# A change to a kernel

A Trainium2 kernel in Tile. Each change is traced through the code before it is run; then its result is given, and at the end why.

## The inputs

From the reference program:

~~~python
D_MODEL = 1024
BATCH = 1
SEQ = 512
DEPTH = 2
MIX_WIDTH = D_MODEL
PLE_DIM = 256
QBLOCK = 128
EPS = 1e-6
W_A = MIX_WIDTH // 4
POOL_WINDOWS = (2, 4, 8, 16)
N_POOL_GROUPS = 4
POOL_GC = W_A // N_POOL_GROUPS
W_B = MIX_WIDTH - W_A
DV_B = 128
H_B = W_B // DV_B
DK_B = DV_B // 2
B_ROT = DK_B // 4
ROPE_THETA = 500000.0
W_C = MIX_WIDTH // 2
DV_C = 128
H_C = W_C // DV_C
D_NOPE = 128
D_ROPE = 64
DQK_C = D_NOPE + D_ROPE
Q_LORA = 256
KV_LORA = 128
MLA_THETA = 10000.0
W_D = MIX_WIDTH - W_C
DK_D = 128
DV_D = 128
H_D = W_D // DV_D
CONV_K = 4
CHUNK = 64
CONV_CH = H_D * (2 * DK_D + DV_D)
EVEN_WIDTHS = (W_A, W_A, 2 * H_B * DK_B, 2 * H_B * DK_B, H_B * DV_B, W_B)
ODD_WIDTHS = (Q_LORA, KV_LORA, D_ROPE, W_C, CONV_CH, H_D, H_D, W_D)
N_MIXERS = 2
N_META = 16
BLOCK = 128
NEG_INF = -1e30
FOX_HEADS = 16
FOX_HEAD_DIM = D_MODEL // FOX_HEADS
FOX_IN = 3 * D_MODEL + FOX_HEADS
FOX_FORGET_BIAS = 2.0
HG_HEADS = 8
HG_KEY_DIM = 128
HG_VAL_DIM = D_MODEL // HG_HEADS
TOP_K = 2
def setup_inputs(seed=0):
    out = dict(first_inputs(seed))
    for name, value in second_inputs(seed + 1).items():
        if name != "x":
            out[name + "_2"] = value
    return out
def setup_inputs(seed=0):
    import zlib
    import numpy as np
    out = dict(_drawn_inputs(seed))
    spreads = {}
    factors = {'ev_pool_scale': 7.374,
     'ev_q_norm': 5.483,
     'ev_k_norm': 5.06,
     'ev_subln': 4.211,
     'od_q_a_norm': 8.0,
     'od_kv_a_norm': 8.0,
     'od_q_norm': 8.0,
     'od_k_norm': 8.0,
     'od_a_log': 2.766,
     'od_o_norm': 7.001,
     'meta_tokens_2': 3.446,
     'fox_norm_2': 6.846,
     'fox_b_f_2': 4.09,
     'fox_q_norm_2': 6.543,
     'fox_k_norm_2': 8.0,
     'hg_norm_2': 5.93,
     'hg_b_f_2': 29.049,
     'hg_lb_logits_2': 4.099,
     'hg_o_norm_2': 8.0,
     'moe_norm_2': 3.715,
     'moe_b_grp_2': 8.0,
     'moe_b_rt_2': 5.928}
    for name, (base, spread) in spreads.items():
        noise = np.random.default_rng([zlib.crc32(name.encode()), seed]).standard_normal(out[name].shape)
        drawn = base * np.exp(spread * noise) if base else spread * noise
        out[name] = jnp.asarray(drawn.astype(out[name].dtype))
    for name, factor in factors.items():
        out[name] = (out[name] * factor).astype(out[name].dtype)
    return out
~~~

## The kernel

This version passes the check below. Parts that the changes do not touch are left out, as marked.

~~~python
import math
from contextlib import ExitStack, contextmanager
import numpy as np
import concourse.bass as bass
import concourse.tile as tile
from concourse import mybir
from concourse._compat import with_exitstack
F32 = mybir.dt.float32
F32R = mybir.dt.float32r
BF = mybir.dt.bfloat16
I32 = mybir.dt.int32
AF = mybir.ActivationFunctionType
ALU = mybir.AluOpType
AX = mybir.AxisListType
PSUM = bass.MemoryType.PSUM
EPS = 1e-6
NEG = -1.0e30
P = 128
D = 1024
def bc(ap, shape):
    return ap.to_broadcast(shape)
class Kern:
    def __init__(self, ctx, tc, A, out):
        self.ctx, self.tc, self.nc, self.A, self.out = ctx, tc, tc.nc, A, out
# ... lines 25 to 31 stand in the diff
    def pool(self, name, bufs=1, **kw):
        return self.tc.tile_pool(name=name, bufs=bufs, reuse_waits="tile", **kw)
    def consts(self):
        nc, c = self.nc, self.const
        with self.pool("ctmp", 1) as t, self.pool("cps", 2, space=PSUM) as ps:
            io = t.tile([P, P], F32, name="io")
            nc.gpsimd.iota(io, pattern=[[1, P]], base=0, channel_multiplier=-1, allow_small_or_imprecise_dtypes=True)
            self.ident = c.tile([P, P], F32, name="ident")
            nc.vector.tensor_scalar(self.ident, io, 0.0, None, op0=ALU.is_equal)
            self.identb = c.tile([P, P], BF, name="identb")
            nc.vector.tensor_copy(self.identb, self.ident)
            self.maskU = c.tile([P, P], BF, name="maskU")
# ... lines 44 to 94 left out
        nc, A = self.nc, self.A
# ... lines 96 to 148 left out
    def rstd(self, pool, ss, n, name, eps=EPS):
# ... lines 150 to 155 left out
        for _ in range(3):
# ... lines 157 to 163 left out
    def split(self, hi, lo, src, hi_eng="act", lo_eng="pool"):
# ... lines 165 to 174 left out
        at = 0
# ... lines 176 to 181 left out
        per = min(nk, self.wcols // nw)
        sub = max(1, 1024 // nw)
        for k0 in range(0, nk, per):
# ... lines 185 to 196 left out
    def proj_tm(self, xh, xl, toks, W, n0, nw, evac, K=D, tile_outer=False):
        nc = self.nc
        nk = K // P
        def step(o, k, wh, wl, t0, tw):
            nc.tensor.matmul(o, xh[:, k, t0:t0 + tw], wh, start=(k == 0), stop=False)
            nc.tensor.matmul(o, xh[:, k, t0:t0 + tw], wl, start=False, stop=False)
            nc.tensor.matmul(o, xl[:, k, t0:t0 + tw], wh, start=False, stop=(k == nk - 1))
        if tile_outer:
            ws = list(self.w_stream(W, K, n0, nw))
            for i, (t0, tw) in enumerate(toks):
                ps = self.psmm.tile([P, 512], F32, name="mm")
                for k, wh, wl in ws:
                    step(ps[:tw, :nw], k, wh, wl, t0, tw)
                evac(i, ps[:tw, :nw])
            return
        ps = [self.psmm.tile([P, 512], F32, name="mm") for _ in toks]
        for k, wh, wl in self.w_stream(W, K, n0, nw):
            for i, (t0, tw) in enumerate(toks):
                step(ps[i][:tw, :nw], k, wh, wl, t0, tw)
        for i, (t0, tw) in enumerate(toks):
            evac(i, ps[i][:tw, :nw])
    def proj_fm(self, xh, xl, cuts, W, n0, nw, evac, K=D):
        nc = self.nc
        nk = K // P
        fs = [(f, min(P, nw - f)) for f in range(0, nw, P)]
        if not isinstance(cuts[0], list):
            cuts = [cuts] * len(fs)
        ps = [[self.psmm.tile([P, 512], F32, name="mm") for _ in cuts[a]] for a in range(len(fs))]
        for k, wh, wl in self.w_stream(W, K, n0, nw):
            for a, (f, fw) in enumerate(fs):
                for b, (t0, tw) in enumerate(cuts[a]):
                    o = ps[a][b][:fw, :tw]
                    nc.tensor.matmul(o, wh[:, f:f + fw], xh[:, k, t0:t0 + tw], start=(k == 0), stop=False)
                    nc.tensor.matmul(o, wh[:, f:f + fw], xl[:, k, t0:t0 + tw], start=False, stop=False)
                    nc.tensor.matmul(o, wl[:, f:f + fw], xh[:, k, t0:t0 + tw], start=False, stop=(k == nk - 1))
        for a, (f, fw) in enumerate(fs):
            for b, (t0, tw) in enumerate(cuts[a]):
                evac(a, b, ps[a][b][:fw, :tw])
    def to_fm(self, pool, src, nk, gain, xh, xl, tag, meta=None, kout=0, pst=None):
# ... lines 236 to 240 left out
            pt = pst.tile([P, 512], F32, name="tp")
# ... lines 242 to 246 left out
            pm = pst.tile([P, 512], F32, name="tp")
# ... lines 248 to 252 left out
    def evac_split(self, ps, hi, lo, g=None):
        nc = self.nc
        if g is None:
            nc.scalar.activation(hi, ps, AF.Copy)
            nc.vector.tensor_sub(lo, ps, hi.bitcast(F32))
        else:
            nc.scalar.activation(hi, ps, AF.Copy, scale=g)
            nc.vector.scalar_tensor_tensor(lo, ps, g, hi.bitcast(F32), op0=ALU.mult, op1=ALU.subtract)
    def norm_fm(self, pool, gname, xh, xl, tag, meta=False):
        nc = self.nc
        ss = pool.tile([P, 5], F32, name=tag + "ss")
# ... lines 264 to 345 left out
        cc, s2, half = self.rope[which]
# ... lines 347 to 353 left out
    def attn_scores_exp(self, pool, mms, n, tag, sums, bufs=3):
# ... lines 355 to 359 left out
        nm = pool.tile([P, 1], F32, name=tag + "nm", bufs=4)
# ... lines 361 to 365 left out
        nc, A, tc = self.nc, self.A, self.tc
        W = A["ev_w_in"][0]
        toks = [(i * P, P) for i in range(4)]
# ... lines 369 to 378 left out
            xh = xp.tile([P, 8, 512], F32R, name="xh")
            xl = xp.tile([P, 8, 512], F32R, name="xl")
# ... lines 381 to 401 left out
            og = sc.tile([P, 4, 6, 128], F32, name="og")
# ... lines 403 to 407 left out
                        def ev(i, ps):
                            if i % 2:
                                nc.scalar.activation(zf[:, i], ps, AF.Copy)
                            else:
                                nc.vector.tensor_copy(zf[:, i], ps)
                        self.proj_tm(xh, xl, toks, W, 512 + 768 * which + 384 * grp, 384, ev)
                        sq = wk.tile([P, 4, 6, 64], F32, name="sq", bufs=1)
                        ss = wk.tile([P, 4, 6], F32, name="ss")
# ... lines 416 to 426 left out
                            pt = self.pstp.tile([P, 512], F32, name="tp")
# ... lines 428 to 438 left out
                        def ev(i, ps):
                            if i % 2:
                                nc.scalar.activation(vt[i], ps, AF.Copy)
                            else:
                                nc.vector.tensor_copy(vt[i], ps)
# ... lines 444 to 449 left out
                            sm = wk.tile([P, 2], F32, name="sm", bufs=4)
# ... lines 451 to 462 left out
                            pt = self.pstp.tile([P, 512], F32, name="tp")
                            for j in range(i + 1):
                                nc.tensor.transpose(pt[:, j * P:(j + 1) * P], a[:, j * P:(j + 1) * P], self.ident)
                            aT = wk.tile([P, 512], F32, name="aT")
# ... lines 467 to 488 left out
                            t = wk.tile([P, 384], F32, name="gt", bufs=3)
# ... lines 490 to 537 left out
                    mh, ml = xp.tile([P, 8, 512], F32R, name="xh"), xp.tile([P, 8, 512], F32R, name="xl")
                    for a in range(2):
                        pa = self.psmm.tile([P, 512], F32, name="mm")
# ... lines 541 to 545 left out
                        pt = self.pstp.tile([P, 512], F32, name="tp")
# ... lines 547 to 561 left out
    def ple_proj(self, li, pool):
        nc, A = self.nc, self.A
        toks = [(i * P, P) for i in range(4)]
        pp = pool.tile([P, 4, D], F32, name="pp")
        wsp = getattr(self, "wsp", None)
        with self.pool("p_k", 1) as wk, self.pool("p_w", 2) as self.wsp:
# ... lines 568 to 575 left out
            for n0 in range(0, D, 512):
                def ev(i, ps):
                    nc.scalar.activation(pp[:, i, n0:n0 + 512], ps, AF.Copy, scale=0.5)
                self.proj_tm(pth, ptl, toks, A["ple_w_proj"][li], n0, 512, ev, K=256)
        self.wsp = wsp
        return pp
    def odd_layer(self):
        nc, A, tc = self.nc, self.A, self.tc
        W = A["od_w_in"][0]
        toks = [(i * P, P) for i in range(4)]
        alt = lambda i, dst, src: (nc.scalar.activation(dst, src, AF.Copy) if i % 2 else nc.vector.tensor_copy(dst, src))
        with ExitStack() as es:
            po = lambda name, bufs=1, **kw: es.enter_context(self.pool(name, bufs, **kw))
            sc = po("o_sc")
            keep = ExitStack()
# ... lines 591 to 597 stand in the diff
            xp = ro("o_x", 1, side="right")
            self.wsp = ro("o_wsp", 2, side="right")
            self.psmm = ro("o_mm", 4, space=PSUM)
            self.pstp = ro("o_tp", 2, space=PSUM)
            self.pss = ro("o_s", 1, space=PSUM)
            self.psn = ro("o_n1", 1, space=PSUM)
            xh = xp.tile([P, 8, 512], F32R, name="xh")
            xl = xp.tile([P, 8, 512], F32R, name="xl")
# ... lines 606 to 608 left out
            gn = sc.tile([P, 1], F32, name="o_gn")
# ... lines 610 to 623 left out
            cqh, cql = kp.tile([P, 2, 512], F32R, name="cqh"), kp.tile([P, 2, 512], F32R, name="cql")
            ckh, ckl = kp.tile([P, 1, 512], F32R, name="ckh"), kp.tile([P, 1, 512], F32R, name="ckl")
            self.lvl = self.level_masks(kp, 6, True, F32)
            kr = kp.tile([P, 4, 1, 64], F32, name="kr")
            ss1 = kp.tile([P, 4, 3], F32, name="ss1")
            with self.pool("o_p1", 2) as wk:
# ... lines 630 to 635 left out
                    sq = wk.tile([P, 512], F32, name="sq1")
# ... lines 637 to 652 left out
                    t = wk.tile([P, 512], F32, name="sq1")
# ... lines 654 to 656 left out
                    t = wk.tile([P, 512], F32, name="sq1")
                    nc.scalar.activation(t, ps, AF.Tanh, scale=0.5)
                    nc.vector.scalar_tensor_tensor(cg[a], t, 1.0, ps, op0=ALU.add, op1=ALU.mult)
                def conv(c):
                    def ev_c(a, b, ps):
                        f = 4 * c + a
                        x = wk.tile([P, 515], F32, name="cx", bufs=4)
                        nc.gpsimd.memset(x[:, 0:3], 0.0)
                        alt(1, x[:, 3:], ps)
                        y = (qT, kT, vT)[c][:, a]
                        nc.vector.tensor_scalar(y, x[:, 0:512], self.col("conv", f), None, op0=ALU.mult)
                        for j in range(1, 4):
                            nc.vector.scalar_tensor_tensor(y, x[:, j:j + 512], self.col("conv", 12 * j + f), y,
                                                           op0=ALU.mult, op1=ALU.add)
                        t = wk.tile([P, 512], F32, name="sq1")
                        self.silu2(y, t)
                    self.proj_fm(xh, xl, [(0, 512)], W, 960 + 512 * c, 512, ev_c)
# ... lines 674 to 689 stand in the diff
                nc.vector.tensor_scalar(n2[:, :, 1], n2[:, :, 1], 4.0 * EPS, None, op0=ALU.add)
                self.l2 = self.rstd(kp, n2, 1.0, "l2", eps=0.0)
            rs_.close()
            mx = ExitStack()
            mo = lambda name, bufs=1, **kw: mx.enter_context(self.pool(name, bufs, **kw))
            self.wraw, self.wcols, self.wsp = raw1, 768, wsp1
            self.psmm = self.pss = mo("o_mm1", 3, space=PSUM)
            self.stag = "mm"
            self.pstp = mo("o_tp1", 1, space=PSUM)
# ... lines 699 to 707 stand in the diff
            self.raw_pool(es, "o_raw2", 4)
            xp = po("o_x2", 1, side="right")
            self.wsp = po("o_wsp2", 4, side="right")
            self.psmm = po("o_mm2", 4, space=PSUM)
            self.pstp = po("o_tp2", 2, space=PSUM)
            pp = self.ple_proj(1, po("o_pp"))
            mh, ml = xp.tile([P, 8, 512], F32R, name="xh"), xp.tile([P, 8, 512], F32R, name="xl")
            for h in range(4):
                self.split(mh[:, h, :], ml[:, h, :], cg[h], lo_eng="dve")
            self.to_fm(sc, [od[:, i].rearrange("p a b -> p (a b)") for i in range(4)], 4, lambda k: on2, mh, ml, "of", kout=4)
# ... lines 718 to 724 stand in the diff
        qn = [wk.tile([P, 512], F32, name=f"qn{h}") for h in range(2)]
        kn = [wk.tile([P, 512], F32, name=f"kn{h}") for h in range(2)]
        qr = wk.tile([P, 512], F32, name="qr")
        krT = wk.tile([P, 512], F32, name="krT")
        vt = wk.tile([P, 4, 2, P], F32, name="vt", bufs=2)
        for which in range(2):
            w = (192, P)[which]
            z = wk.tile([P, 4, 2, 192], F32, name="zq", bufs=2)[:, :, :, 0:w]
            def ev(i, ps):
                if which == 0:
                    alt(i, z[:, i], ps.rearrange("p (a b) -> p a b", a=2))
                else:
                    pv = ps.rearrange("p (h a b) -> p h a b", h=2, a=2)
                    alt(i, z[:, i], pv[:, :, 0, :])
                    alt(i + 1, vt[:, i], pv[:, :, 1, :])
# ... lines 740 to 760 left out
            for a in range(3):
                pt = self.pstp.tile([P, 512], F32, name="tp")
                for i in range(4):
                    src = z[:, i, a, 0:P] if a < 2 else ro[:, i].rearrange("p a b -> p (a b)")
                    nc.tensor.transpose(pt[:, i * P:(i + 1) * P], src, self.ident)
                if which == 0 and a < 2:
# ... lines 767 to 772 stand in the diff
            for i in range(4):
                n = P * (i + 1)
                sm = wk.tile([P, 1], F32, name="sm", bufs=2)
# ... lines 776 to 781 left out
                pt = self.pstp.tile([P, 512], F32, name="tp")
                for j in range(i + 1):
                    nc.tensor.transpose(pt[:, j * P:(j + 1) * P], p[:, j * P:(j + 1) * P], self.ident)
                aT = wk.tile([P, 512], F32, name="aT", bufs=2)
# ... lines 786 to 794 left out
        T = lambda name: kp.tile([P, 4, 4], F32, name=name)
        W = lambda name: wk.tile([P, 4, 4], F32, name=name, bufs=1)
# ... lines 797 to 818 left out
    def delta(self, wk, qT, kT, vT, od, dg):
# ... lines 820 to 822 left out
        T = lambda name: wk.tile([P, 4, 4], F32, name=name)
# ... lines 824 to 829 left out
        S = wk.tile([P, 4, P], F32, name="S")
        nc.vector.memset(S, 0.0)
        mb = lambda m: bc(m[:, None, :], [P, 4, P])
# ... lines 833 to 845 stand in the diff
            for h in range(4):
                nc.scalar.activation(gt[:, h], gt[:, h], AF.Exp, bias=ngc[:, i, h:h + 1])
                nc.scalar.activation(L[:, h], L[:, h], AF.Exp, bias=gc[:, i, h:h + 1], scale=-1.0)
            nc.gpsimd.tensor_mul(qd, qT[:, :, sl], qd)
# ... lines 850 to 854 left out
            for h in range(4):
                nc.vector.scalar_tensor_tensor(L[:, h], pkk[:, h], b2[:, i, h:h + 1], L[:, h], op0=ALU.mult, op1=ALU.mult)
            nc.vector.tensor_mul(gt, pqk, gt)
            pk, pv = PS(), PS()
            for h in range(4):
# ... lines 860 to 866 stand in the diff
            nc.vector.tensor_mul(vb, pv, cb(hb))
            X, Z = B("X", 2), B("Z", 2)
            nc.vector.scalar_tensor_tensor(X, L, -1.0, mb(self.lvl[0]), op0=ALU.mult, op1=ALU.mult)
            nc.vector.tensor_add(X, X, mb(self.ident))
            pz = PS()
            for h in range(4):
# ... lines 873 to 879 stand in the diff
                    nc.tensor.matmul(py[:, h], M[:, h], Z[:, h], start=True, stop=True)
                Y = B("Y", 2)
                nc.scalar.activation(Y, py, AF.Copy)
# ... lines 883 to 885 left out
                if lv < 5:
# ... lines 887 to 889 left out
                    nc.vector.tensor_sub(X, X, px)
                nc.vector.tensor_sub(Z, Z, pd)
            pu, pw = PS(), PS()
            for h in range(4):
# ... lines 894 to 902 stand in the diff
                for h in range(4):
                    nc.tensor.matmul(pws[r, h], Wt[:, h, r], S[:, h], start=True, stop=True)
                vn = B("vn")
                nc.vector.tensor_sub(vn[r], U[r], pws[r])
                po_ = PS(self.psc)
# ... lines 908 to 916 left out
            sq = wk.tile([P, P], F32, name="osq")
            ss = wk.tile([P, 4], F32, name="oss")
            for h in range(4):
                nc.scalar.activation(sq, od[:, i, h], AF.Square, accum_out=ss[:, h:h + 1])
            nc.vector.tensor_mul(ss, ss, rq[:, i])
            nc.vector.tensor_mul(ss, ss, rq[:, i])
            r = self.rstd(wk, ss, 128, "or")
# ... lines 924 to 929 stand in the diff
        nc.vector.scalar_tensor_tensor(e, x, -1.0, x, op0=ALU.mult, op1=ALU.min)
        nc.scalar.activation(e, e, AF.Exp)
# ... lines 932 to 943 left out
    def fox_layer(self):
        nc, A, tc = self.nc, self.A, self.tc
        W = A["fox_w_in_2"][0]
# ... lines 947 to 963 stand in the diff
            nc.vector.scalar_tensor_tensor(gqk, self.col("fox_q_norm_2"), 0.125, self.col("fox_k_norm_2"),
                                           op0=ALU.mult, op1=ALU.mult)
            chl = sc.tile([P, T], F32R, name="chl")
            sel = sc.tile([P, 16], F32R, name="sel")
            mk16 = sc.tile([16, 16], F32, name="mk16")
            with self.pool("f_c", 1) as wk:
# ... lines 970 to 977 left out
                on = wk.tile([16, T], F32, name="on")
# ... lines 979 to 987 left out
                nc.vector.tensor_scalar(s1, io, -32.0, None, op0=ALU.is_equal)
                nc.vector.scalar_tensor_tensor(sel, io, 0.0, s1, op0=ALU.is_equal, op1=ALU.add)
# ... lines 990 to 1090 stand in the diff
        T = 528
        cuts = [(0, 264), (264, 264)]
        toks = [(16 + i * P, P) for i in range(4)] + [(0, 16)]
        with ExitStack() as es:
            po = lambda name, bufs=1, **kw: es.enter_context(self.pool(name, bufs, **kw))
# ... lines 1096 to 1104 left out
            xh = xp.tile([P, 8, T], F32R, name="xh")
            xl = xp.tile([P, 8, T], F32R, name="xl")
# ... lines 1107 to 1126 left out
            vm = sc.tile([16, D], F32, name="vm")
            ob = [sc.tile([P, 8, P], F32, name=f"ob{i}") for i in range(4)]
            for n0 in range(0, D, 512):
                def ev_v(i, ps):
                    nc.scalar.activation((vt[i] if i < 4 else vm)[:, n0:n0 + 512], ps, AF.Copy)
# ... lines 1132 to 1136 left out
                    def ev(a, b, ps):
                        if a == 0:
                            nc.scalar.activation(q, ps, AF.Silu)
                        else:
                            nc.scalar.activation(fb[:, 264 * b:264 * b + 264], ps, AF.Exp, bias=nbf[:, h:h + 1], scale=-1.0)
# ... lines 1142 to 1146 left out
                    sq = wk.tile([P, 8, P], F32, name="sq", bufs=1)
                    nc.gpsimd.tensor_mul(sq, ob[i], ob[i])
                    ss = wk.tile([P, 8], F32, name="ss")
# ... lines 1150 to 1162 left out
            mh, ml = xp.tile([P, 8, 512], F32R, name="xh"), xp.tile([P, 8, 512], F32R, name="xl")
            self.to_fm(sc, [o.rearrange("p a b -> p (a b)") for o in ob], 8, lambda k: self.col("hg_o_norm"), mh, ml, "gf")
            self.out_proj(mh, ml, A["hg_w_out_2"][0])
    def hg_head(self, wk, psa, h, q, fb, lb, lc, tiny, cont, vt, vm, ob):
        nc = self.nc
        T = 528
# ... lines 1169 to 1174 left out
        nc.scalar.activation(lf, fb, AF.Ln, bias=tiny)
# ... lines 1176 to 1181 left out
        at = 0
# ... lines 1183 to 1193 left out
        for lv in range(-1, 7):
            if lv < 0:
                lt, rt = kx, q
            else:
# ... lines 1198 to 1200 left out
                E = t5("E", 512)
# ... lines 1202 to 1218 left out
        pt = self.pstp.tile([P, 512], F32, name="tp")
# ... lines 1220 to 1225 left out
        S = t5("S", 512, bufs=1)
        pS = psa.tile([P, 512], F32, name="mm")
# ... lines 1228 to 1234 left out
        pO = self.psmm.tile([P, 512], F32, name="mm")
# ... lines 1236 to 1251 left out
        nc, A, tc = self.nc, self.A, self.tc
        meta = li == 0
# ... lines 1254 to 1256 left out
        T = 4 * P + (16 if meta else 0)
# ... lines 1258 to 1300 left out
                oh = wk.tile([P, 5, 256], F32R, name="oh", bufs=1)
# ... lines 1302 to 1334 left out
                    pt = pa.tile([P, 512], F32, name="pt")
# ... lines 1336 to 1386 left out
    def overflow(self, li, nt, hs, hh, hl, D1, D2, rws, cnt, nbi):
        nc, A, tc = self.nc, self.A, self.tc
        rows = [P] * 4 + [16]
        T = 4 * P + (16 if nt == 5 else 0)
# ... lines 1391 to 1394 left out
        with tc.If(nb > 0):
            with self.pool("v_k", 1) as wk, self.pool("v_p", 1, space=PSUM) as ps:
# ... lines 1397 to 1399 left out
                V, X = wk.tile([P, 32, 8], F32, name="V"), wk.tile([P, 32, 8], F32, name="X")
# ... lines 1401 to 1430 left out
                    oh = wk.tile([P, 5, 64], F32R, name="oh")
# ... lines 1432 to 1497 left out
    def route(self, wk, ps, li, nt, hs, hh, hl, D1, D2, G1, G2, rws, cnt, nbi):
        nc, A = self.nc, self.A
# ... lines 1500 to 1506 left out
        ss = wk.tile([P, 5], F32, name="ss")
# ... lines 1508 to 1523 left out
                pt = ps.tile([P, 512], F32, name="tp")
# ... lines 1525 to 1537 left out
        S = lambda n, k: wk.tile([P, 5, k], F32, name=n)
# ... lines 1539 to 1542 left out
        R = lambda n: wk.tile([P, 5], F32, name=n)
# ... lines 1544 to 1558 left out
        nc.vector.tensor_reduce(gs, ge, axis=AX.X, op=ALU.add)
# ... lines 1560 to 1588 left out
        before = wk.tile([P, P], F32, name="before")
        nc.gpsimd.iota(before, pattern=[[1, P]], base=0, channel_multiplier=-1, allow_small_or_imprecise_dtypes=True)
        nc.vector.tensor_scalar(before, before, 0.0, None, op0=ALU.is_gt)
        pr = ps.tile([P, 512], F32, name="tp")
# ... lines 1593 to 1615 left out
        nc.vector.tensor_reduce(nbf, F, axis=AX.XY, op=ALU.add)
        nc.vector.tensor_copy(nbi, nbf)
        for x, v in enumerate((D1, D2, G1, G2)):
            pr = ps.tile([P, 512], F32, name="tp")
            for i in range(4):
                nc.tensor.matmul(pr[:, i * P:(i + 1) * P], bc(v[:, i:i + 1], [P, P]), self.ident, start=True, stop=True)
            nc.scalar.activation(rws[:, x, 0:512], pr, AF.Copy)
            if nt == 5:
# ... lines 1624 to 1630 stand in the diff
        for n0 in range(0, D, 512):
# ... lines 1632 to 1638 stand in the diff
        hh, hl = xp.tile([P, 8, 512], F32R, name="xh"), xp.tile([P, 8, 512], F32R, name="xl")
        self.to_fm(wk, self.h, 8, None, hh, hl, "ph")
        for n0 in range(0, D, 512):
            def ev(i, ps):
                t = wk.tile([P, 512], F32, name="sg", bufs=4)
                h = self.h[i][:, n0:n0 + 512]
                nc.scalar.activation(t, ps, AF.Tanh, scale=0.5)
                nc.vector.scalar_tensor_tensor(t, t, 1.0, pp[:, i, n0:n0 + 512], op0=ALU.add, op1=ALU.mult)
                nc.vector.tensor_add(h, h, t)
            self.proj_tm(hh, hl, toks, A["ple_w_gate"][li], n0, 512, ev, tile_outer=(n0 > 0))
    def program(self):
# ... lines 1650 to 1663 stand in the diff
@with_exitstack
def tile_kernel(ctx: ExitStack, tc: tile.TileContext, A, out):
    Kern(ctx, tc, A, out).program()
# ... lines 1667 to 1675 left out
def kernel(**inputs):
# ... lines 1677 to 1688 left out
    for i, (shape, dtype) in enumerate(_OUTS):
        dt = _mybir.dt.from_np(_np.dtype(dtype))
        outs.append(nc.dram_tensor(f"out_{i}_dram", shape, dt, kind="ExternalOutput").ap())
# ... lines 1692 to 1695 left out
~~~

## The check

Each version is built for the chip and then run in the instruction-level simulator with its race detector on. The run must end, and the outputs must be finite and agree with the reference within bounds. A version can fail by a data race, a semaphore race, a deadlock, NaN or inf, wrong values, a read of memory that it has not written, or a refusal by the build. The simulator fills memory that was never written with NaN and refuses most reads of bytes that still belong to an earlier tile. Tile gives a tile its slot at its first write; tiles of one tag take their slots in the order in which the code first writes them, while other ready work may be reordered; a deadlock over slots is found when the kernel is built. The race detector takes semaphore waits and drains, with what follows from them, as order. Queue order serves between TensorE's matmuls and transposes, except in the row-tile case below; on another engine it does not order a compute instruction's write after an earlier compute instruction's read, whatever the distance. It also counts as data races, when nothing orders them, two engines on one PSUM bank and 32-partition quadrant, reads included; two matmuls from different row tiles of one tiling mode into one bank and quadrant; and two Pool instructions in which different Q7 cores both read or both write the same 16 partitions, the cores being counted from each operand's start partition. A wait on an engine's compute instruction covers its earlier compute instructions. Most reads of SBUF or PSUM bytes last written under another tensor's name are refused, padding included.

## Change 1, to the kernel above

~~~diff
--- before.py
+++ after.py
@@ -25,7 +25,6 @@
         self.const = ctx.enter_context(self.pool("const", 1))
         self.hp = ctx.enter_context(self.pool("hp", 1))
         self.h = [self.hp.tile([P, D], F32, name=f"h{i}") for i in range(4)]
-        self.hm = self.hp.tile([16, D], F32, name="hm")
         self.uid = 0
     def raw_pool(self, es, name, bufs, cols=2048):
         self.wraw, self.wcols = es.enter_context(self.pool(name, bufs, side="right")), cols
@@ -591,7 +590,7 @@
             kp = keep.enter_context(self.pool("o_keep", 1))
             rs_ = ExitStack()
             ro = lambda name, bufs=1, **kw: rs_.enter_context(self.pool(name, bufs, **kw))
-            self.raw_pool(keep, "o_raw1", 2, 768)
+            self.raw_pool(keep, "o_raw1", 1, 768)
             raw1 = self.wraw
             wsp1 = keep.enter_context(self.pool("o_wsp1", 1, side="right"))
             self.raw_pool(rs_, "o_raw", 3)
@@ -674,16 +673,18 @@
                 conv(0)
                 conv(1)
                 self.proj_tm(xh, xl, toks, W, 2504, 512, ev_dg)
-                conv(2)
-                self.proj_fm(xh, xl, [(0, 512)], W, 448, 512, ev_cg)
                 pn = self.psn.tile([P, 512], F32, name="n")
-                for c in range(2):
+                def sumsq(c):
                     for a in range(4):
-                        t = wk.tile([P, 512], F32, name="sq1")
-                        nc.scalar.activation(t, (qT, kT)[c][:, a], AF.Square)
+                        t = wk.tile([P, 515], F32, name="cx", bufs=4)
+                        nc.scalar.activation(t[:, 0:512], (qT, kT)[c][:, a], AF.Square)
                         for i in range(4):
                             j = (i * 2 + c) * 4 + a
                             nc.tensor.matmul(pn[:, j:j + 1], t[:, i * P:(i + 1) * P], self.ones[:, 0:1], start=True, stop=True)
+                sumsq(0)
+                conv(2)
+                sumsq(1)
+                self.proj_fm(xh, xl, [(0, 512)], W, 448, 512, ev_cg)
                 n2 = wk.tile([P, 4, 2, 4], F32, name="n2", bufs=1)
                 nc.vector.tensor_copy(n2.rearrange("p i c h -> p (i c h)"), pn[:, :32])
                 nc.vector.tensor_scalar(n2[:, :, 0], n2[:, :, 0], 128.0, 512.0 * EPS, op0=ALU.mult, op1=ALU.add)
@@ -699,9 +700,11 @@
             self.psd = mo("o_d1", 2, space=PSUM)
             self.psc = mo("o_c1", 2, space=PSUM)
             ml_, dl = mo("o_mla", 1), mo("o_dl", 1)
-            self.mla_pair(ml_, 0, cqh, cql, ckh, ckl, kr, ss1, gn, gq, cg)
+            mprep = lambda g: self.mla_prep(ml_, g, cqh, cql, ckh, ckl, kr, ss1, gn, gq)
+            m0 = mprep(0)
             self.delta(dl, qT, kT, vT, od, dg)
-            self.mla_pair(ml_, 1, cqh, cql, ckh, ckl, kr, ss1, gn, gq, cg)
+            self.mla_attend(ml_, 0, cg, *m0)
+            self.mla_attend(ml_, 1, cg, *mprep(1))
             mx.close()
             keep.close()
             self.stag = "s"
@@ -718,7 +721,7 @@
             self.out_proj(mh, ml, A["od_w_out"][0])
             with self.pool("o_ple", 1) as wk:
                 self.ple(1, xp, wk, pp)
-    def mla_pair(self, wk, g, cqh, cql, ckh, ckl, kr, ss1, gn, gq, cg):
+    def mla_prep(self, wk, g, cqh, cql, ckh, ckl, kr, ss1, gn, gq):
         nc, A = self.nc, self.A
         toks = [(i * P, P) for i in range(4)]
         alt = lambda i, dst, src: (nc.scalar.activation(dst, src, AF.Copy) if i % 2 else nc.vector.tensor_copy(dst, src))
@@ -767,6 +770,9 @@
                     nc.vector.tensor_scalar(qn[a], pt, gn, None, op0=ALU.mult)
                 else:
                     nc.scalar.activation(((qn + [qr]), (kn + [krT]))[which][a], pt, AF.Copy)
+        return qn, qr, kn, krT, vt
+    def mla_attend(self, wk, g, cg, qn, qr, kn, krT, vt):
+        nc = self.nc
         for a in range(2):
             b = 64 * a
             po_ = self.psmm.tile([P, 512], F32, name="mm")
@@ -833,13 +839,13 @@
         def PS(pool=None):
             t = (pool or self.psd).tile([P, 512], F32, name="c" if pool is self.psc else "d")
             return t.rearrange("p (h c) -> p h c", h=4)
-        for i in range(4):
+        B = lambda name, bufs=1: wk.tile([P, 4, P], F32, name=name, bufs=bufs)
+        def prep(i):
             sl = slice(i * P, (i + 1) * P)
-            B = lambda name, bufs=1: wk.tile([P, 4, P], F32, name=name, bufs=bufs)
             pgr = PS()
             for h in range(4):
                 nc.tensor.matmul(pgr[:, h], bc(g[:, i, h:h + 1], [P, P]), self.trib, start=True, stop=True)
-            gt, L, qd = B("gt", 2), B("L", 2), B("qd", 2)
+            gt, L, qd = B("gt", 3), B("L", 2), B("qd", 3)
             nc.vector.tensor_add(gt, pgr, mb(self.madd))
             nc.vector.tensor_add(L, pgr, mb(self.mstr))
             nc.scalar.activation(qd, pgr, AF.Exp)
@@ -860,7 +866,7 @@
                 nc.tensor.transpose(pk[:, h], kT[:, h, sl], self.ident)
             for h in range(4):
                 nc.tensor.transpose(pv[:, h], vT[:, h, sl], self.ident)
-            kbe, kdec, vb = B("kbe"), B("kdec", 2), B("vb")
+            kbe, kdec, vb = B("kbe"), B("kdec", 3), B("vb")
             cb = lambda t: bc(t[:, i, :, None], [P, 4, P])
             nc.vector.tensor_mul(kbe, pk, cb(be))
             nc.vector.tensor_mul(kdec, pk, cb(kd))
@@ -873,7 +879,7 @@
                 nc.tensor.transpose(pz[:, h], X[:, h], self.ident)
             nc.scalar.activation(Z, pz, AF.Copy)
             for lv in range(1, 6):
-                M = B("M", 2)
+                M = B("M")
                 (nc.vector if lv == 1 else nc.gpsimd).tensor_mul(M, L, mb(self.lvl[lv]))
                 py = PS()
                 for h in range(4):
@@ -894,9 +900,11 @@
                 nc.tensor.matmul(pu[:, h], Z[:, h], vb[:, h], start=True, stop=True)
             for h in range(4):
                 nc.tensor.matmul(pw[:, h], kbe[:, h], Z[:, h], start=True, stop=True)
-            U, Wt = B("U", 2), B("Wt", 2)
+            U, Wt = B("U", 3), B("Wt", 3)
             nc.scalar.activation(U, pu, AF.Copy)
             nc.scalar.activation(Wt, pw, AF.Copy)
+            return U, Wt, qd, gt, kdec
+        def chain(i, U, Wt, qd, gt, kdec):
             for c in range(2):
                 r = slice(64 * c, 64 * c + 64)
                 pws = PS(self.psc)
@@ -924,6 +932,11 @@
             nc.vector.tensor_mul(r, r, rq[:, i])
             nc.vector.tensor_mul(od[:, i], od[:, i], bc(r[:, :, None], [P, 4, P]))
             nc.gpsimd.tensor_mul(od[:, i], od[:, i], dg[:, i])
+        pre = [prep(0)]
+        for i in range(4):
+            if i < 3:
+                pre.append(prep(i + 1))
+            chain(i, *pre[i])
     def softplus(self, wk, out, x, shp, tag):
         nc = self.nc
         e, u, d = (wk.tile(shp, F32, name=tag + n) for n in "eud")
@@ -947,17 +960,22 @@
         T = 528
         cuts = [(0, 264), (264, 264)]
         toks = [(16 + i * P, P) for i in range(4)] + [(0, 16)]
+        alt = lambda i, dst, src: (nc.scalar.activation(dst, src, AF.Copy) if i % 2 else nc.vector.tensor_copy(dst, src))
         with ExitStack() as es:
             po = lambda name, bufs=1, **kw: es.enter_context(self.pool(name, bufs, **kw))
-            self.raw_pool(es, "f_raw", 4)
+            self.raw_pool(es, "f_raw", 2)
             xp = po("f_x", 1, side="right")
-            self.wsp = po("f_wsp", 2, side="right")
+            self.wsp = po("f_wsp", 4, side="right")
             sc = po("f_sc")
-            self.psmm = po("f_mm", 5, space=PSUM)
+            self.psmm = po("f_mm", 3, space=PSUM)
             self.pstp = po("f_tp", 1, space=PSUM)
-            self.pss = po("f_s", 2, space=PSUM)
+            self.pss = po("f_s", 3, space=PSUM)
+            pso = po("f_po", 1, space=PSUM)
+            nc.scalar.preload_act_table_set("natural_log_exp_and_others")
             xh = xp.tile([P, 8, T], F32R, name="xh")
             xl = xp.tile([P, 8, T], F32R, name="xl")
+            mh = sc.tile([P, 8, T], F32R, name="mh")
+            ml = sc.tile([P, 8, T], F32R, name="ml")
             with self.pool("f_n", 1) as npool:
                 self.norm_fm(npool, "fox_norm", xh, xl, "f", meta=True)
             gqk = sc.tile([P, 1], F32, name="gqk")
@@ -990,101 +1008,139 @@
                 nc.vector.tensor_scalar(mk16, io[:16], 0.0, NEG, op0=ALU.is_gt, op1=ALU.mult)
             vt = [sc.tile([P, D], F32, name=f"v{i}") for i in range(4)]
             vm = sc.tile([16, D], F32, name="vm")
-            for n0 in range(0, D, 512):
-                def ev_v(i, ps):
-                    nc.scalar.activation((vt[i] if i < 4 else vm)[:, n0:n0 + 512], ps, AF.Copy)
-                self.proj_tm(xh, xl, toks, W, 2048 + n0, 512, ev_v)
-            oh = po("f_o", 1)
-            mh = oh.tile([P, 8, T], F32R, name="mh")
-            ml = oh.tile([P, 8, T], F32R, name="ml")
-            with self.pool("f_wk", 2) as wk:
-                for c in range(8):
-                    qk = {}
-                    def ev_q(a, b, ps):
-                        if b == 0:
-                            qk[a] = wk.tile([P, T], F32, name="qk"[a] + "T", bufs=2)
-                        d = qk[a][:, 264 * b:264 * b + 264]
-                        nc.scalar.activation(d, ps, AF.Copy)
-                        sq = wk.tile([P, 264], F32, name="sq", bufs=2)
-                        nc.gpsimd.tensor_mul(sq, d, d)
-                        pq = self.pss.tile([P, 512], F32, name="s")[:, :264]
+            qm, km = sc.tile([P, 8, 16], F32, name="qm"), sc.tile([P, 8, 16], F32, name="km")
+            wk = po("f_wk", 2)
+            def qk_pair(c):
+                out = []
+                for a in range(2):
+                    d = wk.tile([P, T], F32, name="qk"[a] + "T", bufs=2)
+                    def ev(_, b, ps):
+                        x = d[:, 264 * b:264 * b + 264]
+                        sq = wk.tile([P, 264], F32, name="sq")
+                        nc.scalar.activation(sq, ps, AF.Square)
+                        nc.vector.tensor_copy(x, ps)
+                        pq = self.psmm.tile([P, 512], F32, name="mm")[:, :264]
                         nc.tensor.matmul(pq, self.blk, sq, start=True, stop=True)
                         nc.scalar.activation(sq, pq, AF.Ln, bias=self.epsc, scale=1.0 / 64)
                         nc.scalar.activation(sq, sq, AF.Exp, scale=-0.5)
                         if a == 0:
-                            nc.vector.scalar_tensor_tensor(d, d, gqk, sq, op0=ALU.mult, op1=ALU.mult)
+                            nc.vector.scalar_tensor_tensor(x, x, gqk, sq, op0=ALU.mult, op1=ALU.mult)
                         else:
-                            nc.gpsimd.tensor_mul(d, d, sq)
-                    self.proj_fm(xh, xl, cuts, W, [(P * c, P), (D + P * c, P)], 256, ev_q)
-                    self.fox_pair(wk, c, qk[0], qk[1], vt, vm, chl, sel, mk16, mh, ml)
-            self.out_proj(mh, ml, A["fox_w_out_2"][0], meta=True)
-    def fox_pair(self, wk, c, qT, kT, vt, vm, chl, sel, mk16, mh, ml):
-        nc = self.nc
-        po_ = self.psmm.tile([P, 512], F32, name="mm")
-        pom = self.psmm.tile([P, 512], F32, name="mm")
-        for a in range(2):
-            h = 2 * c + a
+                            nc.gpsimd.tensor_mul(x, x, sq)
+                        if b == 0:
+                            nc.gpsimd.tensor_copy((qm, km)[a][:, c], x[:, 0:16])
+                    self.proj_fm(xh, xl, cuts, W, a * D + P * c, P, ev)
+                    out.append(d)
+                return out
+            def v_proj():
+                for n0 in range(0, D, 512):
+                    def ev_v(i, ps):
+                        alt(i, (vt[i] if i < 4 else vm)[:, n0:n0 + 512], ps)
+                    self.proj_tm(xh, xl, toks, W, 2048 + n0, 512, ev_v, tile_outer=True)
+            def attend(c, qT, kT):
+                pot = pso.tile([P, 512], F32, name="o").rearrange("p (a i d) -> p a i d", a=2, i=4)
+                su = wk.tile([P, 2, 4], F32, name="su")
+                for i in range(4):
+                    n = 16 + P * (i + 1)
+                    k0 = 0 if i < 3 else 16
+                    w = n - k0
+                    ss = [self.pss.tile([P, 512], F32, name="s") for _ in range(2)]
+                    sl = [bc(sel[:, 2 * c + a:2 * c + a + 1], [P, P]) for a in range(2)]
+                    qs = [qT[64 * a:64 * a + 64, 16 + i * P:16 + i * P + P] for a in range(2)]
+                    for a in range(2):
+                        nc.tensor.matmul(ss[a][:, :w], qs[a], kT[64 * a:64 * a + 64, k0:n], start=True, stop=False)
+                    for a in range(2):
+                        nc.tensor.matmul(ss[a][:, :w], sl[a], chl[:, k0:n], start=False, stop=False)
+                        nc.tensor.matmul(ss[a][:, w - P:w], self.identb, self.maskU, start=False, stop=True)
+                    if k0:
+                        sm = self.pss.tile([P, 512], F32, name="s")
+                        for a in range(2):
+                            o = sm[:, 16 * a:16 * a + 16]
+                            mm = nc.tensor.matmul(o, qs[a], kT[64 * a:64 * a + 64, 0:16], start=True, stop=False)
+                            if a:
+                                tc.keep_in_program_order(mm)
+                            nc.tensor.matmul(o, sl[a], chl[:, 0:16], start=False, stop=True)
+                    nm = wk.tile([P, 2, 2], F32, name="nm", bufs=3)
+                    for a in range(2):
+                        nc.vector.tensor_reduce(nm[:, 0, a:a + 1], ss[a][:, :w], axis=AX.X, op=ALU.max, negate=True)
+                    if k0:
+                        nc.vector.tensor_reduce(nm[:, 1], sm[:, 0:32].rearrange("p (a k) -> p a k", a=2), axis=AX.X,
+                                                op=ALU.max, negate=True)
+                        nc.vector.tensor_tensor(nm[:, 0], nm[:, 0], nm[:, 1], op=ALU.min)
+                        s2 = wk.tile([P, 2], F32, name="s2")
+                    for a in range(2):
+                        h = 2 * c + a
+                        vs = slice(64 * h, 64 * h + 64)
+                        p = wk.tile([P, T], F32, name="p", bufs=3)
+                        nc.scalar.activation(p[:, k0:n], ss[a][:, :w], AF.Exp, bias=nm[:, 0, a:a + 1], accum_out=su[:, a, i:i + 1])
+                        if k0:
+                            nc.scalar.activation(p[:, 0:16], sm[:, 16 * a:16 * a + 16], AF.Exp, bias=nm[:, 0, a:a + 1],
+                                                 accum_out=s2[:, a:a + 1])
+                        pt = self.pstp.tile([P, 512], F32, name="tp")
+                        for j in range(i + 1):
+                            nc.tensor.transpose(pt[:, j * P:(j + 1) * P], p[:, 16 + j * P:16 + (j + 1) * P], self.ident)
+                        tm = sm[:16, 256 + P * a:256 + P * a + P] if k0 else pt[:16, (i + 1) * P:(i + 2) * P]
+                        nc.tensor.transpose(tm, p[:, 0:16], self.ident)
+                        aT = wk.tile([P, 512], F32, name="aT", bufs=3)
+                        aTm = wk.tile([16, P], F32, name="aTm", bufs=3)
+                        alt(1, aT[:, :P * (i + 1)], pt[:, :P * (i + 1)])
+                        alt(0, aTm, tm)
+                        nc.tensor.matmul(pot[:, a, i], aTm, vm[:, vs], start=True, stop=False)
+                        for j in range(i + 1):
+                            nc.tensor.matmul(pot[:, a, i], aT[:, j * P:(j + 1) * P], vt[j][:, vs], start=False, stop=(j == i))
+                    if k0:
+                        nc.vector.tensor_add(su[:, :, 3], su[:, :, 3], s2)
+                nc.vector.reciprocal(su, su)
+                og = wk.tile([P, 4, 2, 64], F32, name="og")
+                nc.vector.tensor_mul(og.rearrange("p i a d -> p a i d"), pot, bc(su[:, :, :, None], [P, 2, 4, 64]))
+                return og
+            def gather(c, og):
+                pt = self.pstp.tile([P, 512], F32, name="tp")
+                for i in range(4):
+                    nc.tensor.transpose(pt[:, i * P:(i + 1) * P], og[:, i].rearrange("p a d -> p (a d)"), self.ident)
+                self.evac_split(pt, mh[:, c, 16:], ml[:, c, 16:])
+            cur = qk_pair(0)
+            v_proj()
+            for c in range(8):
+                og = attend(c, *cur)
+                if c < 7:
+                    cur = qk_pair(c + 1)
+                gather(c, og)
+            self.fox_meta(wk, qm, km, vm, chl, sel, mk16, mh, ml)
+            self.out_proj(mh, ml, A["fox_w_out_2"][0], meta=True, tile_outer=True)
+    def fox_meta(self, wk, qm, km, vm, chl, sel, mk16, mh, ml):
+        nc = self.nc
+        s = self.pss.tile([P, 512], F32, name="s")
+        for h in range(16):
+            c, a = divmod(h, 2)
             r = slice(64 * a, 64 * a + 64)
-            vs = slice(64 * h, 64 * h + 64)
-            sl = bc(sel[:, h:h + 1], [P, P])
-            ptm = self.psmm.tile([P, 512], F32, name="mm")
-            aTs = []
-            s = self.pss.tile([P, 512], F32, name="s")[:16, :16]
-            nc.tensor.matmul(s, qT[r, 0:16], kT[r, 0:16], start=True, stop=False)
-            nc.tensor.matmul(s, sl[:, :16], chl[:, 0:16], start=False, stop=True)
-            sm = wk.tile([16, 16], F32, name="sm16")
-            nc.vector.tensor_add(sm, s, mk16)
-            nm = wk.tile([16, 1], F32, name="nm16")
-            nc.vector.tensor_reduce(nm, sm, axis=AX.X, op=ALU.max, negate=True)
-            su = wk.tile([16, 1], F32, name="su16")
-            nc.scalar.activation(sm, sm, AF.Exp, bias=nm, accum_out=su)
-            nc.vector.reciprocal(su, su)
-            nc.vector.tensor_scalar(sm, sm, su, None, op0=ALU.mult)
-            pt = self.pstp.tile([P, 512], F32, name="tp")
-            nc.tensor.transpose(pt[:16, :16], sm, self.ident[:16, :16])
-            smT = wk.tile([16, 16], F32, name="sm16T")
-            nc.vector.tensor_copy(smT, pt[:16, :16])
-            nc.tensor.matmul(pom[r, 0:16], vm[:, vs], smT, start=True, stop=True)
-            for i in range(4):
-                n = 16 + P * (i + 1)
-                pieces = [(0, n)] if n <= 512 else [(0, 264), (264, n - 264)]
-                p = wk.tile([P, 528], F32, name="p", bufs=3)
-                nm = wk.tile([P, 2], F32, name="nm", bufs=4)
-                su = wk.tile([P, 2], F32, name="su", bufs=4)
-                ss = []
-                for j, (s0, sw) in enumerate(pieces):
-                    s = self.pss.tile([P, 512], F32, name="s")
-                    last = j == len(pieces) - 1
-                    nc.tensor.matmul(s[:, :sw], qT[r, 16 + i * P:16 + i * P + P], kT[r, s0:s0 + sw], start=True, stop=False)
-                    nc.tensor.matmul(s[:, :sw], sl, chl[:, s0:s0 + sw], start=False, stop=not last)
-                    if last:
-                        nc.tensor.matmul(s[:, sw - P:sw], self.identb, self.maskU, start=False, stop=True)
-                    nc.vector.tensor_reduce(nm[:, j:j + 1], s[:, :sw], axis=AX.X, op=ALU.max, negate=True)
-                    ss.append(s)
-                if len(pieces) == 2:
-                    nc.vector.tensor_tensor(nm[:, 0:1], nm[:, 0:1], nm[:, 1:2], op=ALU.min)
-                for j, (s0, sw) in enumerate(pieces):
-                    nc.scalar.activation(p[:, s0:s0 + sw], ss[j][:, :sw], AF.Exp, bias=nm[:, 0:1], accum_out=su[:, j:j + 1])
-                if len(pieces) == 2:
-                    nc.vector.tensor_add(su[:, 0:1], su[:, 0:1], su[:, 1:2])
-                nc.vector.reciprocal(su[:, 0:1], su[:, 0:1])
-                nc.vector.tensor_scalar(p[:, :n], p[:, :n], su[:, 0:1], None, op0=ALU.mult)
-                nc.tensor.transpose(ptm[:16, i * P:(i + 1) * P], p[:, 0:16], self.ident)
-                pt = self.pstp.tile([P, 512], F32, name="tp")
-                for j in range(i + 1):
-                    nc.tensor.transpose(pt[:, j * P:(j + 1) * P], p[:, 16 + j * P:16 + (j + 1) * P], self.ident)
-                aT = wk.tile([P, 512], F32, name="aT", bufs=4)
-                nc.scalar.activation(aT[:, :P * (i + 1)], pt[:, :P * (i + 1)], AF.Copy)
-                aTs.append(aT)
-            aTm = wk.tile([16, 512], F32, name="aTm", bufs=2)
-            nc.vector.tensor_copy(aTm, ptm[:16])
-            for i in range(4):
-                o = po_[r, i * P:(i + 1) * P]
-                nc.tensor.matmul(o, vm[:, vs], aTm[:, i * P:(i + 1) * P], start=True, stop=False)
-                for j in range(i + 1):
-                    nc.tensor.matmul(o, vt[j][:, vs], aTs[i][:, j * P:(j + 1) * P], start=False, stop=(j == i))
-        self.evac_split(po_, mh[:, c, 16:], ml[:, c, 16:])
-        self.evac_split(pom[:, 0:16], mh[:, c, 0:16], ml[:, c, 0:16])
+            o = s[:16, 16 * h:16 * h + 16]
+            mm = nc.tensor.matmul(o, qm[r, c], km[r, c], start=True, stop=False)
+            if h:
+                self.tc.keep_in_program_order(mm)
+            nc.tensor.matmul(o, bc(sel[:, h:h + 1], [P, 16]), chl[:, 0:16], start=False, stop=True)
+        sv = s[:16, 0:256].rearrange("p (h k) -> p h k", h=16)
+        p = wk.tile([16, 16, 16], F32, name="mp", bufs=1)
+        nc.vector.tensor_add(p, sv, bc(mk16[:, None, :], [16, 16, 16]))
+        mx, su = wk.tile([16, 16], F32, name="mmx", bufs=1), wk.tile([16, 16], F32, name="msu", bufs=1)
+        nc.vector.tensor_reduce(mx, p, axis=AX.X, op=ALU.max)
+        nc.vector.tensor_sub(p, p, bc(mx[:, :, None], [16, 16, 16]))
+        nc.scalar.activation(p, p, AF.Exp)
+        nc.vector.tensor_reduce(su, p, axis=AX.X, op=ALU.add)
+        nc.vector.reciprocal(su, su)
+        nc.vector.tensor_mul(p, p, bc(su[:, :, None], [16, 16, 16]))
+        pt = self.pss.tile([P, 512], F32, name="s")
+        for h in range(16):
+            nc.tensor.transpose(pt[:16, 16 * h:16 * h + 16], p[:, h], self.ident[:16, :16])
+        pT = wk.tile([16, 256], F32, name="mpT", bufs=1)
+        nc.vector.tensor_copy(pT, pt[:16, 0:256])
+        pom = self.pss.tile([P, 512], F32, name="s")
+        for h in range(16):
+            c, a = divmod(h, 2)
+            nc.tensor.matmul(pom[64 * a:64 * a + 64, 16 * c:16 * c + 16], vm[:, 64 * h:64 * h + 64], pT[:, 16 * h:16 * h + 16],
+                             start=True, stop=True)
+        pv = pom[:, 0:128].rearrange("p (c q) -> p c q", c=8)
+        self.evac_split(pv, mh[:, :, 0:16], ml[:, :, 0:16])
     def hgrn_layer(self):
         nc, A, tc = self.nc, self.A, self.tc
         W = A["hg_w_in_2"][0]
@@ -1624,7 +1680,7 @@
                 pr = ps.tile([P, 512], F32, name="pl")
                 nc.tensor.matmul(pr[:, 0:16], bc(v[:16, 4:5], [16, P]), self.ident[:16, :16], start=True, stop=True)
                 nc.vector.tensor_copy(rws[:, x, 512:528], pr[:, 0:16])
-    def out_proj(self, mh, ml, W, meta=False):
+    def out_proj(self, mh, ml, W, meta=False, tile_outer=False):
         nc = self.nc
         off = 16 if meta else 0
         toks = [(off + i * P, P) for i in range(4)] + ([(0, 16)] if meta else [])
@@ -1632,7 +1688,7 @@
             def ev(i, ps):
                 h = self.h[i][:, n0:n0 + 512] if i < 4 else self.hm[:, n0:n0 + 512]
                 nc.vector.tensor_add(h, h, ps)
-            self.proj_tm(mh, ml, toks, W, n0, 512, ev)
+            self.proj_tm(mh, ml, toks, W, n0, 512, ev, tile_outer=tile_outer)
     def ple(self, li, xp, wk, pp):
         nc, A = self.nc, self.A
         toks = [(i * P, P) for i in range(4)]
@@ -1650,14 +1706,16 @@
         nc, A = self.nc, self.A
         for i in range(4):
             nc.sync.dma_start(self.h[i], A["x"][0, i * P:(i + 1) * P, :])
-        nc.sync.dma_start(self.hm, A["meta_tokens_2"])
         self.consts()
         self.rope_tables()
         self.even_layer()
         self.odd_layer()
-        self.fox_layer()
-        self.moe_layer(0)
-        self.hgrn_layer()
+        with self.pool("meta") as mp:
+            self.hm = mp.tile([16, D], F32, name="hm")
+            nc.sync.dma_start(self.hm, A["meta_tokens_2"])
+            self.fox_layer()
+            self.moe_layer(0)
+            self.hgrn_layer()
         self.moe_layer(1)
         for i in range(4):
             nc.sync.dma_start(self.out[0, i * P:(i + 1) * P, :], self.h[i])
~~~

### Trace

1. Hunks in order.
- `hm` leaves pool `hp`.
- `o_raw1` goes from 2 bufs to 1.
- `sumsq` is interleaved with `conv(2)`; its scratch moves to tag `cx`; it writes `pn`.
- `mla_pair` splits into `mla_prep` and `mla_attend`; attend 0 moves after `delta`.
- `delta` splits into `prep` and `chain`; `gt`, `qd`, `kdec`, `U`, `Wt` get 3 bufs, `M` gets 1.
- Fox pools: `f_raw` 2, `f_wsp` 4, PSUM `f_mm` 3, `f_tp` 1, `f_s` 3, `f_po` 1; a table preload; `mh`, `ml` move to `sc`.
- New `qk_pair`, `v_proj`, `attend`, `gather`, `fox_meta`; tiles `qm`, `km`, `pot`, `sm`, `su`, `s2`, `og`.
- `out_proj` gains `tile_outer`.
- `hm` is allocated and loaded in pool `meta`, which closes before `moe_layer(1)`.

2. `hm`. The DMA precedes `fox_layer`. `moe_layer` has `meta = li == 0`, so layer 1 takes the path without meta rows. Whether the even or odd layer reads `hm` lies in lines left out.

3. `sumsq`. `j = (i*2+c)*4+a` runs 0..31, each column written once with `start=True, stop=True`. The Trainium skill, "PSUM — Partial Sum Buffer", states that such a start clears bits, not data, so earlier columns survive. `qT`, `kT` are final after `conv(0)`, `conv(1)`. `t[:, 0:512]` is written and only columns below 512 are read. Each `cx` tile's readers need no later `cx` tile, so four slots turn over without a cycle. `pn` has its own pool.

4. `delta`. Write order: prep 0, prep 1, chain 0, prep 2, chain 1, prep 3, chain 2, chain 3. `U` of prep 3 is the fourth tile on three slots and needs chain 0, which is written earlier. `M` with one slot: level lv+1 waits on the `py` matmuls of level lv, which depend only on earlier work. SBUF grows by five tiles of 2 KiB less one, 8 KiB per partition, offset partly by `o_raw1` and `hm`; the total cannot be formed.

5. MLA. `qn`, `kn`, `qr`, `krT` have one slot each; `mprep(1)` is written after attend 0, which releases them. Attend 0 needs `mm` slots that prep 0 has released. With `o_raw1` at 1, `w_stream` is left out and cannot be traced.

6. Fox PSUM count: 3+1+3+1 = 8 banks, equal to the former 5+1+2. `pot` is 2×4×64 = 512 columns, one bank. The left-out `f_c` block may use `psmm`; it is not visible.

7. `qk_pair`: can tag `mm` deadlock? `proj_fm` with `nw = 128` takes 2 tiles; `ev` for b=0 takes the third as `pq`; b=1 needs a fourth, freed by `ps[0][0]` or the first `pq`. For a=1 the two new tiles wait on readers written earlier. No cycle. ScalarE `Square` and VectorE `tensor_copy` both read `ps`; Tile serialises two engines on one bank within a tensor. GpSimd touches only SBUF `x`, `sq`, `qm`, `km`, all from partition 0.

8. `tile_outer`. `ws = list(self.w_stream(...))` holds all eight k slices alive across five token tiles. With `wcols` 2048 and `nw` 512, `per = 4`, `sub = 2`: eight k in groups of two make four split tiles, against `f_wsp` 4. The raw tiles number two, against `f_raw` 2. The count fits if the split follows `sub`; those lines are left out. `v_proj` writes `vt[0..3]` and `vm` over both halves before `attend(0)`.

9. `attend`, widths. i=0: n=144, w=144; i=2: n=400; i=3: n=528, k0=16, w=512. The `tm` slice of `pt` ends at 256, 384, 512 for i=0..2. For i=3 it is `sm[:16, 256:384]` or `384:512`, clear of score columns 0..31. At i=3 tag `s` holds `ss[0]`, `ss[1]`, `sm`: three tiles, three slots, waiting only on i=2's exponentials. The diagonal mask covers the last 128 columns, as before.

10. Row tiles in `ss`. `qs[0]` starts at partition 0 and `qs[1]` at 64, but `ss[0]` and `ss[1]` are separate live tiles, hence separate banks.

11. Row tiles in `sm`. Both heads write one tile, all four quadrants:
`mm = nc.tensor.matmul(o, qs[a], kT[64 * a:64 * a + 64, 0:16], start=True, stop=False)`.
For a=0 the row tile is partitions 0..63, for a=1 64..127, same 64-row mode, same bank. The Trainium skill, "PSUM — Partial Sum Buffer", states that different row tiles may not access one bank together, that software must synchronise them, and warns that disjoint columns still collide. What orders them? The added line is `tc.keep_in_program_order(mm)`; the Trainium skill does not say what it emits. Its name promises order of issue. That serves the written-bits: a=1's start must not fall between a=0's start and its `sl[0]` accumulation. Between the two lies `matmul(o, sl[a], chl[:, 0:16], ...)`, a full 128-row matmul. Queue order serves from the a=0 matmul to it and from it to the a=1 matmul, since each pair differs in tiling mode, and what follows from an order counts. The sequence is row tile 0, full array, row tile 1, and the kept order guarantees the full-array matmul stays between. This appears to close the suspicion, with doubt left on whether chained queue order satisfies the pairwise rule.

12. `fox_meta` has the same pattern over h=0..15: `qm[r, c]` alternates partitions 0 and 64 into `s[:16, ...]`, each followed by a 128-row `sel` matmul and held by `keep_in_program_order`. The removed code gave each head its own `s` tile. No operand dependency adds a semaphore wait here. Step 11 is therefore too lenient: h=0 and h=1 are two matmuls from different row tiles of one mode into one bank and quadrant 0, with no wait or drain printed between them, and the check excepts exactly that pair from queue order. The closure rests on an unknown call, not on a printed wait.

13. Values. `pot[:, a, i]` groups each complete before the next start in program order; normalisation by `su` is deferred, with `s2` added at i=3. Groups have disjoint columns, and each start needs its own `aTm`, produced through the single `tp` slot after the previous `aT` copy. `og` transposed gives partitions `(a d)`, matching `mh[:, c]`. `pom` covers 128 partitions × 128 columns. `mh` columns 0..527 are all written.

14. Weighing. No space, slot or value fault follows from the printed lines. The riskiest access is the a=1 matmul into `sm` at c=0, i=3, met before `fox_meta`. The only closing lines are `tc.keep_in_program_order(mm)` and the intervening full-array matmul. Under the rule as stated, no semaphore wait separates the two row tiles, yet the mode change between them and the pinned order favour acceptance nearly as much. The stated exception is explicit, so the forecast is a PSUM bank race in `sm`, with a pass the close second.

Verdict before the run: it fails with a data race (chance of passing: 46 in 100).

### Result

The version failed with a data race.

~~~text
PsumBankConflict: PSUM bank conflict (core 0): PE WRITE(s_8029) and the earlier PE WRITE(s_8029) both use PSUM bank 5, partitions 0-31, and nothing orders them: the earlier instruction is PE instruction #4073 and engine PE is only synchronized with PE instructions through #4062. PSUM collision: two Tensor Engine matmuls from different row tiles (stationary operands at SBUF partitions 0 and 64, tiling mode 64x128) write the same PSUM bank quadrant (partitions 0-127 and 0-127) without ordering. The PE array runs different row tiles of one tiling mode concurrently; on trn2 this is NRT error 1004 (PSUM_COLLISION) at 4 or more fp32 columns per matmul and silently wrong sums at 1-2 columns.
Prior Instruction I-8030 :  PE Matmult wait:S[Activation_49]>=621 out=[dt.float32@s_8029_set:[[512, 128], [1, 16]]] in=[dt.float32@kT_7534_set:[[528, 64], [1, 16]], dt.float32@qT_7460_set+400:[[528, 64], [1, 128]]] start_tensor_calc=True stop_tensor_calc=False tile_size=(64, 128) tile_position=(0, 0) 
Current Instruction I-8032 :  PE Matmult out=[dt.float32@s_8029_set+16:[[512, 128], [1, 16]]] in=[dt.float32@kT_7534_set+33792:[[528, 64], [1, 16]], dt.float32@qT_7460_set+34192:[[528, 64], [1, 128]]] start_tensor_calc=True stop_tensor_calc=False tile_size=(64, 128) tile_position=(64, 0) 
~~~

## Trying a fix

Steps 11 and 12 found this. I-8030 and I-8032 are the heads' score matmuls into `sm`, s_8029 in bank 5, from partitions 0 and 64, both 64x128. The earlier one is PE #4073, and PE is synchronized only through #4062. Each row tile needs its own PSUM tile, in `fox_meta` too.

~~~diff
--- before.py
+++ after.py
@@ -1054,10 +1054,8 @@
                         nc.tensor.matmul(ss[a][:, w - P:w], self.identb, self.maskU, start=False, stop=True)
                     if k0:
-                        sm = self.pss.tile([P, 512], F32, name="s")
+                        sm = [self.pss.tile([P, 512], F32, name="s"), self.psmm.tile([P, 512], F32, name="mm")]
                         for a in range(2):
-                            o = sm[:, 16 * a:16 * a + 16]
-                            mm = nc.tensor.matmul(o, qs[a], kT[64 * a:64 * a + 64, 0:16], start=True, stop=False)
-                            if a:
-                                tc.keep_in_program_order(mm)
+                            o = sm[a][:, 0:16]
+                            nc.tensor.matmul(o, qs[a], kT[64 * a:64 * a + 64, 0:16], start=True, stop=False)
                             nc.tensor.matmul(o, sl[a], chl[:, 0:16], start=False, stop=True)
                     nm = wk.tile([P, 2, 2], F32, name="nm", bufs=3)
@@ -1065,6 +1063,6 @@
                         nc.vector.tensor_reduce(nm[:, 0, a:a + 1], ss[a][:, :w], axis=AX.X, op=ALU.max, negate=True)
                     if k0:
-                        nc.vector.tensor_reduce(nm[:, 1], sm[:, 0:32].rearrange("p (a k) -> p a k", a=2), axis=AX.X,
-                                                op=ALU.max, negate=True)
+                        for a in range(2):
+                            nc.vector.tensor_reduce(nm[:, 1, a:a + 1], sm[a][:, 0:16], axis=AX.X, op=ALU.max, negate=True)
                         nc.vector.tensor_tensor(nm[:, 0], nm[:, 0], nm[:, 1], op=ALU.min)
                         s2 = wk.tile([P, 2], F32, name="s2")
@@ -1075,10 +1073,10 @@
                         nc.scalar.activation(p[:, k0:n], ss[a][:, :w], AF.Exp, bias=nm[:, 0, a:a + 1], accum_out=su[:, a, i:i + 1])
                         if k0:
-                            nc.scalar.activation(p[:, 0:16], sm[:, 16 * a:16 * a + 16], AF.Exp, bias=nm[:, 0, a:a + 1],
+                            nc.scalar.activation(p[:, 0:16], sm[a][:, 0:16], AF.Exp, bias=nm[:, 0, a:a + 1],
                                                  accum_out=s2[:, a:a + 1])
                         pt = self.pstp.tile([P, 512], F32, name="tp")
                         for j in range(i + 1):
                             nc.tensor.transpose(pt[:, j * P:(j + 1) * P], p[:, 16 + j * P:16 + (j + 1) * P], self.ident)
-                        tm = sm[:16, 256 + P * a:256 + P * a + P] if k0 else pt[:16, (i + 1) * P:(i + 2) * P]
+                        tm = sm[a][:16, 256:256 + P] if k0 else pt[:16, (i + 1) * P:(i + 2) * P]
                         nc.tensor.transpose(tm, p[:, 0:16], self.ident)
                         aT = wk.tile([P, 512], F32, name="aT", bufs=3)
@@ -1111,16 +1109,19 @@
     def fox_meta(self, wk, qm, km, vm, chl, sel, mk16, mh, ml):
         nc = self.nc
-        s = self.pss.tile([P, 512], F32, name="s")
-        for h in range(16):
-            c, a = divmod(h, 2)
+        s = [self.pss.tile([P, 512], F32, name="s") for _ in range(2)]
+        for a in range(2):
             r = slice(64 * a, 64 * a + 64)
-            o = s[:16, 16 * h:16 * h + 16]
-            mm = nc.tensor.matmul(o, qm[r, c], km[r, c], start=True, stop=False)
-            if h:
-                self.tc.keep_in_program_order(mm)
-            nc.tensor.matmul(o, bc(sel[:, h:h + 1], [P, 16]), chl[:, 0:16], start=False, stop=True)
-        sv = s[:16, 0:256].rearrange("p (h k) -> p h k", h=16)
+            for c in range(8):
+                h = 2 * c + a
+                o = s[a][:16, 16 * c:16 * c + 16]
+                mm = nc.tensor.matmul(o, qm[r, c], km[r, c], start=True, stop=False)
+                if c:
+                    self.tc.keep_in_program_order(mm)
+                nc.tensor.matmul(o, bc(sel[:, h:h + 1], [P, 16]), chl[:, 0:16], start=False, stop=True)
         p = wk.tile([16, 16, 16], F32, name="mp", bufs=1)
-        nc.vector.tensor_add(p, sv, bc(mk16[:, None, :], [16, 16, 16]))
+        pa = p.rearrange("q (c a) k -> q c a k", a=2)
+        for a in range(2):
+            sv = s[a][:16, 0:128].rearrange("p (c k) -> p c k", c=8)
+            nc.vector.tensor_add(pa[:, :, a], sv, bc(mk16[:, None, :], [16, 8, 16]))
         mx, su = wk.tile([16, 16], F32, name="mmx", bufs=1), wk.tile([16, 16], F32, name="msu", bufs=1)
         nc.vector.tensor_reduce(mx, p, axis=AX.X, op=ALU.max)
~~~

Each bank now takes one row tile while its tile lives, and slot reuse waits on readers. PSUM stays at eight banks: the second `sm` borrows one of three `mm` slots, written before the next `qk_pair`, so no cycle follows. The kept order still guards starts within each `fox_meta` tile. `pot` at i=3 and everything after `attend(0)` remain untested, which leaves a moderate risk. Chance of passing: 74 in 100.

The patched version passed the check.

The run confirms that a tile per row tile in `attend` and `fox_meta` clears the race and that the patched kernel passes the check; it was not run on a chip. The patch cures the fault. It gives up the single `sm` tile: head 1 now competes with `qk_pair` for the `mm` slots. "Each row tile needs its own PSUM tile" overstates: a semaphore wait between the two would also order them. The `fox_meta` hunk was not tested alone.

## Why change 1 failed

The rule comes from the message and the Trainium skill, "PSUM — Partial Sum Buffer": different row tiles must not use one bank together, and software must synchronise them. `tc.keep_in_program_order(mm)` and the `sl[a]` matmul did not supply that order. The earlier kernel took a fresh `s` tile per head.

On a chip, overlapping 16-column writes would raise error 1004; whether an intervening 128-row matmul prevents the overlap was not run.

The trace in hindsight. Step 11 found the pair; step 12 decided it by applying the row-tile exception, and step 14 ranked `sm` first.

Step 11 is false in "This appears to close the suspicion": chained queue order does not order the two row tiles, as step 12 corrected. Step 13 is false in "produced through the single `tp` slot": at `i = 3`, `tm` is a slice of `sm`. Step 9 is inexact in "waiting only on i=2's exponentials": i=2 holds two of the three slots of tag `s`, and the third was last held by an earlier row block's tile.

The result settles the open doubt: `keep_in_program_order` gave I-8032 no wait. In the patched version each tile of `fox_meta` takes the heads of one start partition, so the pattern of step 12 is gone, and the call stays only between heads of one tile. That version keeps every pool's buffer count and adds no SBUF tile, and its pass settles the space and slot doubts of steps 4, 5, 6 and 8; these and step 2 rested on left-out lines.

To carry over. When matmuls of one tiling mode write one PSUM bank and quadrant from different row tiles, such as heads whose operands start at partitions 0 and 64, check for a semaphore wait or a drain between them, or give each row tile its own PSUM tile. A call to pin the issue order and a full-array matmul written between them did not satisfy the race detector.
